# A change to a kernel

A Trainium2 kernel in Tile for eight cores. Each change is traced through the code before it is run; then its result is given, and at the end why.

## The inputs

From the reference program:

~~~python
D_MODEL = 1024
BATCH = 1
SEQ = 1024
DEPTH = 1
CTX_LEN = 256
GRID_W = 64
POOL_WIDTH = D_MODEL
POOL_GROUPS = 4
POOL_GROUP_DIM = POOL_WIDTH // POOL_GROUPS
POOL_WINDOWS = (2, 4, 8, 16)
N_HEADS = 16
QK_NOPE = 128
QK_ROPE = 64
V_DIM = 128
Q_LORA = 256
KV_LORA = 128
MLA_WIDTH = N_HEADS * V_DIM
ROPE_THETA = 10000.0
Q_BLOCK = 128
NORM_EPS = 1e-6
IN_SPLITS = (POOL_WIDTH, POOL_WIDTH, Q_LORA, KV_LORA + QK_ROPE, MLA_WIDTH, D_MODEL, D_MODEL)
IN_WIDTH = sum(IN_SPLITS)
kernel_name = "hybrid_pool_mla_prefix_dit_block"
_drawn_inputs = setup_float32
def setup_float32(seed: int = 0) -> dict:
    key = jax.random.key(0)
    ks = jax.random.split(key, 20)
    f32 = jnp.float32
    n = lambda k, shape, s: jax.random.normal(k, shape, f32) * s
    return {
        "x": n(ks[0], (BATCH, SEQ, D_MODEL), 1.0),
        "c": n(ks[1], (BATCH, D_MODEL), 1.0),
        "ctx": n(ks[2], (BATCH, CTX_LEN, D_MODEL), 1.0),
        "c_ctx": n(ks[3], (D_MODEL,), 1.0),
        "ada_w": n(ks[4], (DEPTH, D_MODEL, 3 * D_MODEL), D_MODEL ** -0.5),
        "ada_b": n(ks[5], (DEPTH, 3 * D_MODEL), 0.02),
        "norm_g": 1.0 + n(ks[6], (DEPTH, D_MODEL), 0.05),
        "w_in": n(ks[7], (DEPTH, D_MODEL, IN_WIDTH), D_MODEL ** -0.5),
        "b_gate": n(ks[8], (DEPTH, 2 * D_MODEL), 0.02),
        "w_pool": n(ks[9], (DEPTH, POOL_GROUPS, POOL_GROUP_DIM, POOL_GROUP_DIM), POOL_GROUP_DIM ** -0.5),
        "pool_scale": 1.0 + n(ks[10], (DEPTH, POOL_WIDTH), 0.1),
        "q_norm_g": 1.0 + n(ks[11], (DEPTH, Q_LORA), 0.05),
        "w_qb": n(ks[12], (DEPTH, Q_LORA, N_HEADS * (QK_NOPE + QK_ROPE)), Q_LORA ** -0.5),
        "kv_norm_g": 1.0 + n(ks[13], (DEPTH, KV_LORA), 0.05),
        "w_kvb": n(ks[14], (DEPTH, KV_LORA, N_HEADS * (QK_NOPE + V_DIM)), KV_LORA ** -0.5),
        "w_proj_pool": n(ks[15], (DEPTH, POOL_WIDTH, D_MODEL), POOL_WIDTH ** -0.5),
        "w_proj_mla": n(ks[16], (DEPTH, MLA_WIDTH, D_MODEL), MLA_WIDTH ** -0.5),
        "w_out": n(ks[17], (DEPTH, D_MODEL, D_MODEL), D_MODEL ** -0.5),
        "final_g": 1.0 + n(ks[18], (D_MODEL,), 0.05),
    }
def setup_float32(seed=0):
    import zlib
    import numpy as np
    out = dict(_drawn_inputs(seed))
    spreads = {}
    factors = {'ctx': 8.0,
     'ada_b': 4.093,
     'norm_g': 2.679,
     'b_gate': 8.0,
     'q_norm_g': 8.0,
     'kv_norm_g': 8.0}
    for name, (base, spread) in spreads.items():
        noise = np.random.default_rng([zlib.crc32(name.encode()), seed]).standard_normal(out[name].shape)
        drawn = base * np.exp(spread * noise) if base else spread * noise
        out[name] = __import__('jax').numpy.asarray(drawn.astype(out[name].dtype))
    for name, factor in factors.items():
        out[name] = (out[name] * factor).astype(out[name].dtype)
    return out
def setup_inputs():
    return {k: jnp.asarray(v).astype(jnp.bfloat16) for k, v in setup_float32(0).items()}
~~~

## The kernel

This version passes the check below. Parts that the changes do not touch are left out, as marked.

~~~python
import contextlib
import numpy as np
from concourse import mybir
import concourse.bass as bass
from concourse.libnrt import PhysicalAddress
from concourse.masks import make_identity
from concourse.replica_groups import get_dma_mask_from_physical, logical_to_physical_core_id
F32 = mybir.dt.float32
BF = mybir.dt.bfloat16
F16 = mybir.dt.float16
AF = mybir.ActivationFunctionType
ALU = mybir.AluOpType
AX = mybir.AxisListType
GROUPS = [list(range(8))]
SYNC = (mybir.DependencyClass.Sync, mybir.DependencyReason.DATA)
def input_shard_spec():
    cores = ("core_a", "core_b", "hbm")
    return {
        "ctx": (None, cores, None),
        "ada_w": (None, None, cores),
        "ada_b": (None, cores),
    }
def _tables():
    grid_w, half = 64, 32
    t_row = np.repeat(np.arange(16, dtype=np.float32), grid_w)
    t_col = np.tile(np.arange(grid_w, dtype=np.float32), 16)
# ... lines 27 to 30 left out
    sgn = np.concatenate([-np.ones(16), np.ones(16), -np.ones(16), np.ones(16)]).astype(np.float32)
    tab = np.zeros((8, 128, 1040), np.float16)
    kt = np.concatenate([cos, sin * sgn], axis=1).astype(np.float32)
    tab[:, :, 0:128] = kt.reshape(8, 128, 128)
    for r in range(8):
        c = cos[r * 128:(r + 1) * 128].T
        s = sin[r * 128:(r + 1) * 128].T
        tab[r, :, 128:256] = np.concatenate([c, c], 0)
        tab[r, :, 256:384] = np.concatenate([s, s], 0)
    rot = np.zeros((128, 128), np.float16)
    for b in range(2):
        for seg in range(2):
            o = b * 64 + seg * 32
            for j in range(16):
                rot[o + 16 + j, o + j] = -1.0
                rot[o + j, o + 16 + j] = 1.0
    tab[:, :, 384:512] = rot
    t = np.arange(1024)
    for g, w in enumerate((2, 4, 8, 16)):
        n = np.clip(t + w // 2, 0, 1024) - np.clip(t - w // 2, 0, 1024)
        tab[:, :, 512 + g * 128:640 + g * 128] = (1.0 / n).reshape(8, 1, 128)
    tab[:, :, 1024:1040] = 1.0
    tab[0, :, 1024:1032] = 0.0
    tab[7, :, 1032:1040] = 0.0
    return tab
def kernel(tc, ins, outs):
    with contextlib.ExitStack() as es:
        E = mybir.EngineType
        es.enter_context(tc.manual_schedule(engines={E.PE, E.DVE, E.Activation, E.SP, E.Pool}))
        _body(tc, ins, outs, es)
def _body(tc, ins, outs, es):
# ... lines 62 to 66 left out
    sb = es.enter_context(tc.sbuf_pool(name="sb", bufs=1))
# ... lines 68 to 73 left out
    def s_tile(shape, dt, name):
        return ps0.tile(shape, dt, name=name, tag="s")
    vec = sb.tile([16, 128], BF, name="vec")
    vec1 = sb.tile([11, 128], BF, name="vec1")
    vec2 = sb.tile([11, 128], BF, name="vec2")
    def rows(ap):
        return ap.rearrange("(k p) -> k p", p=128)
# ... lines 81 to 84 left out
    ada = wp.tile([128, 8, 384], BF, name="ada", tag="wch")
# ... lines 86 to 88 left out
    xh = sb.tile([48, 1024], BF, name="xh")
    pid = nc.sync.partition_id()
    xo = sb.tile([128, 1024], BF, name="xo")
# ... lines 92 to 96 left out
    wqkv = wp.tile([128, 8, 448], BF, name="wqkv", tag="wch")
    nc.sync.dma_start(out=wqkv[:, 0:4, :], in_=w_in[:, 0:4, 2048:2496])
    nc.sync.dma_start(out=wqkv[:, 4:6, :], in_=w_in[:, 4:6, 2048:2496])
    ones_b = sb.tile([128, 128], BF, name="ones_b")
    nc.vector.memset(ones_b[:], 1.0)
    def po_alloc(shape, dt, name):
        return psr.tile(shape, dt, name=name, tag="po")
    def sm_alloc(shape, dt, name):
        return psr.tile(shape, dt, name=name, tag="sm")
    def dummies(n):
        pdm = psr.tile([128, 128], F32, name="pdm", tag="f")
        for _ in range(n):
            nc.tensor.matmul(pdm[:], lhsT=ones_b[:], rhs=ones_b[:], start=True, stop=True, skip_group_check=True)
    dummies(26)
    idb = sb.tile([128, 128], BF, name="idb")
    make_identity(nc, idb[:])
    mhalf = sb.tile([128, 4], F32, name="mhalf")
    nc.gpsimd.memset(mhalf[:], -0.5)
    warm = sb.tile([128, 1], F32, name="warm")
    nc.scalar.activation(warm[:], mhalf[:, 0:1], AF.Tanh)
    idh = sb.tile([128, 128], F16, name="idh")
    nc.vector.tensor_copy(idh[:], idb[:])
    st = sb.tile([128, 8], F32, name="st")
    nc.vector.memset(st[:], 1.0)
    s3 = sb.tile([128, 4], F32, name="s3")
    nc.vector.memset(s3[:], 1.0)
    ones_h = sb.tile([128, 128], F16, name="ones_h")
# ... lines 124 to 127 left out
    qrp = sb.tile([128, 16, 128], F16, name="qrp")
    cka = sb.tile([128, 10, 129], F16, name="cka")
    nc.gpsimd.memset(qrp[:], 0.0)
    nc.gpsimd.memset(cka[:, :, 128:129], 1.0)
    krx = sb.tile([128, 8, 128], F16, name="krx")
    nc.vector.memset(krx[64:128], 0.0)
    def rsqrt(dst, src, eps=1e-6):
        nc.gpsimd.tensor_scalar(src, src, eps, None, ALU.add)
        nc.gpsimd.tensor_tensor(dst, src, mhalf[:, 0:1], ALU.pow)
    pv = s_tile([128, 16], BF, "pv")
    nc.tensor.transpose(pv[:], vec[:], idb[0:16, 0:16])
    vc = sb.tile([128, 16], F32, name="vc")
    nc.vector.tensor_copy(vc[:], pv[:])
    th = sb.tile([128, 16], F32, name="th")
    nc.scalar.activation(th[:], vc[:], AF.Tanh, scale=0.5)
    nc.vector.tensor_scalar(th[:], th[:], 0.5, 0.5, ALU.mult, ALU.add)
    sc = sb.tile([128, 2, 8], F16, name="sc")
    nc.vector.tensor_tensor(sc[:].rearrange("p a k -> p (a k)"), th[:], vc[:], ALU.mult)
    dummies(8)
    pv1 = s_tile([128, 11], BF, "pv1")
    nc.tensor.transpose(pv1[:], vec1[:], idb[0:11, 0:11])
    vc1 = sb.tile([128, 11], F32, name="vc1")
    nc.vector.tensor_copy(vc1[:], pv1[:])
    pa = s_tile([128, 3, 2], F32, "pa")
    for hh in range(2):
        for i in range(3):
# ... lines 154 to 157 left out
    adm = sb.tile([128, 3, 2], F32, name="adm")
    junk = sb.tile([128, 1024], BF, name="junk")
    junk2 = sb.tile([128, 1024], BF, name="junk2")
    nc.vector.scalar_tensor_tensor(junk2[:, 0:512], xo[:, 0:512], 1.0 / 1024, xo[:, 0:512], ALU.mult, ALU.mult, accum_out=st[:, 4:5])
    adm_i = nc.vector.tensor_tensor(adm[:], pa[:], vc1[:, 8:11].unsqueeze(2).to_broadcast([128, 3, 2]), ALU.add)
    pv2 = s_tile([128, 11], BF, "pv2")
    nc.tensor.transpose(pv2[:], vec2[:], idb[0:11, 0:11])
    vc2 = sb.tile([128, 11], F32, name="vc2")
    ps_half = sb.tile([128, 8], F32, name="ps_half")
    nc.scalar.activation(junk[:, 512:1024], xo[:, 512:1024], AF.Square, scale=1.0 / 32, accum_out=st[:, 0:1])
    adg = sb.tile([128, 8, 6], F32, name="adg")
    with tc.collective(replica_groups=GROUPS, shared_outs=[adg[:]], sems=1) as cc:
        inc = cc.remote_dma_broadcast_einops(adg[:], adm[:].rearrange("p a b -> p (a b)"),
                                             remote_sem=cc.sems[0], repeat="R p f -> S p R f")
        nc.scalar.activation(junk2[0:48, 512:1024], xh[:, 512:1024], AF.Square, scale=1.0 / 32, accum_out=st[0:48, 1:2])
        nc.scalar.copy(vc2[:], pv2[:])
        nc.vector.scalar_tensor_tensor(st[:, 0:1], st[:, 0:1], 1e-6, st[:, 4:5], ALU.add, ALU.add)
        nc.gpsimd.tensor_tensor(st[:, 2:3], st[:, 0:1], mhalf[:, 0:1], ALU.pow)
        nc.vector.scalar_tensor_tensor(junk[0:48, 0:512], xh[:, 0:512], 1.0 / 1024, xh[:, 0:512], ALU.mult, ALU.mult, accum_out=st[0:48, 5:6])
        nc.vector.scalar_tensor_tensor(st[0:48, 1:2], st[0:48, 1:2], 1e-6, st[0:48, 5:6], ALU.add, ALU.add)
        nc.gpsimd.tensor_tensor(st[:, 3:4], st[:, 1:2], mhalf[:, 0:1], ALU.pow)
        cc.wait_inc(cc.sems[0], inc, acquire=[adg[:]])
    av = adg[:].rearrange("p r (i w) -> p (r i) w", w=2)
    dgh = sb.tile([48, 48], F16, name="dgh")
    dgx = sb.tile([128, 128], F16, name="dgx")
    nc.vector.tensor_scalar(dgx[:], idh[:], st[:, 2:3], None, ALU.mult)
    AB = sb.tile([128, 2, 8, 2], F32, name="AB")
    nc.vector.scalar_tensor_tensor(AB[:, 0], av[:, 8:16, :], 1.0,
                                   vc1[:, 0:8].unsqueeze(2).to_broadcast([128, 8, 2]), ALU.add, ALU.mult)
    nc.vector.tensor_copy(AB[:, 1], av[:, 0:8, :])
    pxo = []
    for ks in (range(4), range(4, 8)):
        t = s_tile([128, 4, 128], F32, "pxo")
        for n, k in enumerate(ks):
            nc.tensor.matmul(t[:, n, :], lhsT=xo[:, k * 128:(k + 1) * 128], rhs=dgx[:], start=True, stop=True)
            pxo.append(t[:, n, :])
    def held(dma, src):
        tc.add_manual_dep(dma.ins, src.ins.name, mybir.DependencyInfo(*SYNC), reason="exchange goes first")
    held(nc.sync.dma_start(out=wqkv[:, 6:8, :], in_=w_in[:, 6:8, 2048:2496]), adm_i)
    tab = sb.tile([128, 1040], F16, name="tab")
    tab_src = d_tab[bass.ds(pid, 1)].rearrange("r p t -> (r p) t")
    nc.sync.dma_start(out=tab[:, 0:512], in_=tab_src[:, 0:512])
    wqbt, wkvt = [], []
    for g in range(4):
        t = sb.tile([128, 2, 768], BF, name=f"wqb{g}")
        wqbt.append(t)
        t = sb.tile([128, 1024], BF, name=f"wkv{g}")
        wkvt.append(t)
    def load_g0():
        nc.sync.dma_start(out=wqbt[0][:], in_=w_qb[:, :, 0:768])
        nc.sync.dma_start(out=wkvt[0][:], in_=ins["w_kvb"][0][:, 0:1024])
    def load_g(g, after=None):
        d1 = nc.sync.dma_start(out=wqbt[g][:], in_=w_qb[:, :, g * 768:(g + 1) * 768])
        d2 = nc.sync.dma_start(out=wkvt[g][:], in_=ins["w_kvb"][0][:, g * 1024:(g + 1) * 1024])
        if after is not None:
            held(d1, after)
    W = {}
    def load_w(nm, col, k0, dst=None, between=None):
        t = dst if dst is not None else wp.tile([128, 8, 512], BF, name="wch", tag="wch")
        src = ins[nm][0].rearrange("(k p) c -> p k c", p=128)[:, k0:k0 + 8, col:col + 512]
        for hh in range(2):
            nc.sync.dma_start(out=t[:, hh * 4:(hh + 1) * 4, :], in_=src[:, hh * 4:(hh + 1) * 4, :])
            if hh == 0 and between is not None:
                between()
        W[(nm, col, k0)] = t
    load_w("w_in", 2496, 0, between=load_g0)
    qan = sb.tile([128, 256], F16, name="qan")
    qaT = sb.tile([128, 2, 128], F16, name="qaT")
    qnT = sb.tile([128, 16, 128], F16, name="qnT", tag="A")
    qtT = sb.tile([128, 16, 128], F16, name="qtT")
    wkT = sb.tile([128, 16, 128], BF, name="wkT", tag="G")
    wqr = sb.tile([128, 2, 16, 64], BF, name="wqr", tag="B")
    qraw = sb.tile([128, 8, 128], F16, name="qraw", tag="D")
    rtmp = sb.tile([128, 8, 128], F16, name="rtmp", tag="E")
    ctmp = sb.tile([128, 8, 128], F16, name="ctmp", tag="F")
    bg = sb.tile([16, 128], BF, name="bg")
    bgT = sb.tile([128, 16], F32, name="bgT")
    rot_t = tab[:, 384:512]
    def q0(g, j0=0, j1=4):
        hs = slice(g * 4 + j0, g * 4 + j1)
        for k in range(2):
            nc.gpsimd.tensor_copy(wqr[:, k, hs], wqbt[g][:, k, j0 * 192:j1 * 192].rearrange("p (h c) -> p h c", c=192)[:, :, 128:192])
    def qA(g, alloc, copy, js=range(4)):
        n = len(js)
        pw = alloc([128, n, 128], BF, "pw")
        for i, j in enumerate(js):
            nc.tensor.transpose(pw[:, i, :], wkvt[g][:, j * 256:j * 256 + 128], idb[:])
        copy(wkT[:, g * 4 + js[0]:g * 4 + js[0] + n, :], pw[:])
    scratch, scratch_rd, deferred = [], [], []
    def qB(g, alloc, copy, js=range(4)):
        pn = alloc([128, len(js), 128], F32, "pn")
        for n, j in enumerate(js):
            for k in range(2):
                m = nc.tensor.matmul(pn[:, n, :], lhsT=wqbt[g][:, k, j * 192:j * 192 + 128], rhs=qaT[:, k, :],
                                 start=(k == 0), stop=(k == 1))
                scratch.append(m.ins)
        scratch_rd.append(copy(qnT[:, g * 4 + js[0]:g * 4 + js[-1] + 1, :], pn[:]))
    def qC(g, alloc, copy, js=range(2)):
        pr = alloc([128, len(js), 128], F32, "pr")
        for n, j in enumerate(js):
            for k in range(2):
                m = nc.tensor.matmul(pr[:, n, :], lhsT=wqr[:, k, g * 4 + 2 * j:g * 4 + 2 * j + 2, :].rearrange("p a c -> p (a c)"),
                                 rhs=qaT[:, k, :], start=(k == 0), stop=(k == 1))
                scratch.append(m.ins)
        scratch_rd.append(copy(qraw[:, g * 2 + js[0]:g * 2 + js[-1] + 1, :], pr[:]))
    def gscale(o, i):
        nc.scalar.activation(o, i, AF.Copy, scale=vc2[:, 2:3])
    def gscaled(o, i):
        deferred.append(lambda: gscale(o, i))
    def qD(g, alloc, copy, js=range(4)):
        pt = alloc([128, len(js), 128], F32, "pt")
        for n, j in enumerate(js):
            h = g * 4 + j
            nc.tensor.matmul(pt[:, n, :], lhsT=wkT[:, h, :], rhs=qnT[:, h, :], start=True, stop=True)
        copy(qtT[:, g * 4 + js[0]:g * 4 + js[-1] + 1, :], pt[:])
    def qE(g, alloc, act, js=range(2), defer=None):
        n = len(js)
        gs = slice(g * 2 + js[0], g * 2 + js[-1] + 1)
        prr = alloc([128, n, 128], F32, "prr")
        nc.tensor.matmul(prr[:], lhsT=rot_t, rhs=qraw[:, gs, :], start=True, stop=True)
        cosb = tab[:, 128:256].unsqueeze(1).to_broadcast([128, n, 128])
        sinb = tab[:, 256:384].unsqueeze(1).to_broadcast([128, n, 128])
        eng = nc.gpsimd if act else nc.vector
        eng.tensor_tensor(ctmp[:, gs, :], qraw[:, gs, :], cosb, ALU.mult)
        def fin_rope():
            if act:
                nc.scalar.copy(rtmp[:, gs, :], prr[:])
                eng.tensor_tensor(rtmp[:, gs, :], rtmp[:, gs, :], sinb, ALU.mult)
            else:
                eng.tensor_tensor(rtmp[:, gs, :], prr[:], sinb, ALU.mult)
            qv = qrp[:].rearrange("p (a two) t -> p a two t", two=2)
            eng.tensor_tensor(qv[0:64, gs, 0, :], ctmp[0:64, gs, :], rtmp[0:64, gs, :], ALU.add)
            eng.tensor_tensor(qv[0:64, gs, 1, :], ctmp[64:128, gs, :], rtmp[64:128, gs, :], ALU.add)
        if defer is None:
            fin_rope()
        else:
            defer.append(fin_rope)
    kx = sb.tile([128, 8, 128], F16, name="kx")
    kcr = sb.tile([128, 8, 64], F16, name="kcr")
    with tc.collective(replica_groups=GROUPS, shared_outs=[krx[:], kx[:], kcr[:], cka[:]], sems=4) as cc:
        gh = sb.tile([128, 8], F16, name="gh")
        nc.gpsimd.tensor_scalar(gh[:], av[:, 16:24, 0], 0.5, None, ALU.mult)
        hx = sb.tile([128, 8, 176], F16, name="hx")
        tmpc = sb.tile([128, 8, 48], F32, name="tmpc")
        pay = sb.tile([128, 256], F16, name="pay")
        payc = sb.tile([32, 256], F16, name="payc")
        nc.vector.tensor_scalar(dgh[:], idh[0:48, 0:48], st[0:48, 3:4], None, ALU.mult)
        pxh = s_tile([128, 8, 48], F32, "pxh")
        for k in range(8):
            nc.tensor.matmul(pxh[:, k, :], lhsT=xh[:, k * 128:(k + 1) * 128], rhs=dgh[:], start=True, stop=True)
        for k in range(4):
            nc.vector.tensor_scalar(hx[:, k, 8:136], pxo[k], AB[:, 0, k, 0:1], AB[:, 1, k, 0:1], ALU.mult, ALU.add)
        nc.vector.tensor_tensor(tmpc[:, :, 0:32], pxh[:, :, 0:32], AB[:, 0, :, 1:2].to_broadcast([128, 8, 32]), ALU.mult)
        nc.vector.tensor_tensor(hx[:, :, 144:176], tmpc[:, :, 0:32], AB[:, 1, :, 1:2].to_broadcast([128, 8, 32]), ALU.add)
        for k in range(4, 8):
            nc.scalar.activation(hx[:, k, 8:136], pxo[k], AF.Identity, bias=AB[:, 1, k, 0:1], scale=AB[:, 0, k, 0:1])
        pq = s_tile([128, 192], F32, "pq")
        pqq = s_tile([128, 256], F32, "pqq")
        pc = s_tile([32, 192], F32, "pc")
        order = (0, 4, 1, 5, 2, 6, 3, 7)
        for n, k in enumerate(order):
            nc.tensor.matmul(pq[:], lhsT=hx[:, k, 8:136], rhs=wqkv[:, k, 256:448], start=(n == 0), stop=(n == 7))
            nc.tensor.matmul(pqq[:], lhsT=hx[:, k, 8:136], rhs=wqkv[:, k, 0:256], start=(n == 0), stop=(n == 7))
        for kc in range(8):
            nc.tensor.matmul(pc[:], lhsT=hx[:, kc, 144:176], rhs=wqkv[:, kc, 256:448], start=(kc == 0), stop=(kc == 7))
        g0 = psr.tile([128, 4, 128], F32, name="pg", tag="f")
        g0_todo = [(k, j) for k in range(8) for j in range(4)]
        def gate0(n):
            for k, j in g0_todo[:n]:
                nc.tensor.matmul(g0[:, j, :], lhsT=W[("w_in", 2496, 0)][:, k, j * 128:(j + 1) * 128], rhs=hx[:, k, 8:136],
                                 start=(k == 0 and j == 0), stop=(k == 7), skip_group_check=True)
            del g0_todo[:n]
        r3 = sb.tile([128, 3], F32, name="r3")
        def addeps(n, p=128):
            nc.vector.tensor_scalar(s3[0:p, n:n + 1], s3[0:p, n:n + 1], 1e-6, None, ALU.add)
        def powr(n, p=128):
            nc.gpsimd.tensor_tensor(r3[0:p, n:n + 1], s3[0:p, n:n + 1], mhalf[0:p, 0:1], ALU.pow)
        nc.vector.memset(pay[:, 192:256], 0.0)
        nc.vector.memset(payc[:, 192:256], 0.0)
        nc.scalar.activation(junk[:, 0:128], pq[:, 0:128], AF.Square, scale=128 ** -0.5, accum_out=s3[:, 0:1])
        nc.scalar.activation(junk[:, 0:256], pqq[:], AF.Square, scale=1.0 / 16, accum_out=s3[:, 2:3])
        t1 = sb.tile([128, 64], F32, name="t1")
        t2 = sb.tile([128, 64], F32, name="t2")
        kv4 = pq[:, 128:192].rearrange("p (s h j) -> p s h j", s=2, h=2)
        sn4 = tab[:, 64:128].rearrange("p (s h j) -> p s h j", s=2, h=2)
        t24 = t2[:].rearrange("p (s h j) -> p s h j", s=2, h=2)
        nc.vector.tensor_tensor(t1[:], pq[:, 128:192], tab[:, 0:64], ALU.mult)
        addeps(0)
        powr(0)
        nc.vector.tensor_tensor(t24[:, :, 0, :], kv4[:, :, 1, :], sn4[:, :, 0, :], ALU.mult)
        nc.vector.tensor_tensor(t24[:, :, 1, :], kv4[:, :, 0, :], sn4[:, :, 1, :], ALU.mult)
        addeps(2)
        powr(2)
        nc.vector.tensor_tensor(pay[:, 128:192], t1[:], t2[:], ALU.add)
        nc.scalar.copy(pay[:, 0:128], pq[:, 0:128])
        nc.scalar.copy(qan[:], pqq[:])
        nc.scalar.activation(junk[0:32, 0:128], pc[:, 0:128], AF.Square, scale=128 ** -0.5, accum_out=s3[0:32, 1:2])
        ppr = s_tile([128, 128], F32, "ppr")
        gate0(4)
        nc.tensor.matmul(ppr[:], lhsT=pay[:, 128:256], rhs=idh[:], start=True, stop=True)
        gate0(4)
        mineR = sb.tile([64, 128], F16, name="mineR")
        nc.scalar.copy(mineR[:], ppr[0:64, :])
        inc0 = cc.remote_dma_broadcast_einops(krx[0:64], mineR[:], remote_sem=cc.sems[0], repeat="R p f -> S p R f")
        dgk = sb.tile([128, 128], F16, name="dgk")
        nc.vector.tensor_scalar(dgk[:], idh[:], r3[:, 0:1], None, ALU.mult)
        addeps(1, 32)
        powr(1, 32)
        q0(0)
        ppt = s_tile([128, 128], F32, "ppt")
        nc.tensor.matmul(ppt[:], lhsT=pay[:, 0:128], rhs=dgk[:], start=True, stop=True)
        dgq = sb.tile([128, 128], F16, name="dgq")
        nc.scalar.activation(dgq[:], idh[:], AF.Copy, scale=r3[:, 2:3])
        nc.scalar.copy(payc[:, 0:192], pc[:])
        mineL = sb.tile([128, 128], F16, name="mineL")
        nc.vector.tensor_copy(mineL[:], ppt[:])
        payN = sb.tile([128, 128], F16, name="payN")
        nc.vector.tensor_scalar(payN[:], pay[:, 0:128], r3[:, 0:1], None, ALU.mult)
        inc1 = cc.remote_dma_broadcast_einops(kx[:], mineL[:], remote_sem=cc.sems[1], repeat="R p f -> S p R f")
        gate0(8)
        pqa = s_tile([128, 2, 128], F32, "pqa")
        for j in range(2):
            nc.tensor.matmul(pqa[:, j, :], lhsT=qan[:, j * 128:(j + 1) * 128], rhs=dgq[:], start=True, stop=True)
        dgc = sb.tile([32, 32], F16, name="dgc")
        nc.vector.tensor_scalar(dgc[:], idh[0:32, 0:32], r3[0:32, 1:2], None, ALU.mult)
        nc.vector.tensor_tensor(qaT[:], pqa[:], vc2[:, 0:2].unsqueeze(2).to_broadcast([128, 2, 128]), ALU.mult)
        ppc = s_tile([128, 64], F32, "ppc")
        nc.tensor.matmul(ppc[:, 32:64], lhsT=payc[:, 128:256], rhs=idh[0:32, 0:32], start=True, stop=True)
        nc.tensor.matmul(ppc[:, 0:32], lhsT=payc[:, 0:128], rhs=dgc[:], start=True, stop=True)
        mineC = sb.tile([128, 64], F16, name="mineC")
        mineC_i = nc.scalar.copy(mineC[:], ppc[:])
        qA(0, sm_alloc, nc.vector.tensor_copy)
        inc2 = cc.remote_dma_broadcast_einops(kcr[:], mineC[:], remote_sem=cc.sems[2], repeat="R p f -> S p R f")
        inc3 = cc.remote_dma_broadcast_einops(cka[:, 0:8, 0:128], payN[:], remote_sem=cc.sems[3], repeat="R p f -> S p R f")
        qB(0, s_tile, nc.scalar.copy, (0, 1))
        qC(0, s_tile, nc.vector.tensor_copy, (0,))
        pgt = po_alloc([8, 128], F16, "pgt")
        nc.tensor.transpose(pgt[:], gh[:], idh[:])
        gr = sb.tile([8, 128], F16, name="gr")
        nc.scalar.copy(gr[:], pgt[:])
        gate0(4)
        qD(0, s_tile, gscale, (0,))
        qD(0, s_tile, gscale, (1,))
        qE(0, s_tile, False, (0,))
        nc.vector.tensor_tensor(tmpc[:, :, 32:48], pxh[:, :, 32:48], AB[:, 0, :, 0:1].to_broadcast([128, 8, 16]), ALU.mult)
        nc.vector.tensor_scalar(ps_half[:], vc2[:, 3:11], 0.5, None, ALU.mult)
        qB(0, po_alloc, nc.scalar.copy, (2, 3))
        qC(0, sm_alloc, nc.vector.tensor_copy, (1,))
        load_g(1, mineC_i)
        q0(1)
        cc.wait_inc(cc.sems[0], inc0, acquire=[krx[:]])
        cc.wait_inc(cc.sems[1], inc1, acquire=[kx[:]])
        cc.wait_inc(cc.sems[2], inc2, acquire=[kcr[:]])
        cc.wait_inc(cc.sems[3], inc3, acquire=[cka[:, 0:8, 0:128]])
    load_w("w_in", 3008, 0)
    nc.sync.dma_start(out=tab[:, 512:1040], in_=tab_src[:, 512:1040])
    nc.sync.dma_start(out=bg[:], in_=ins["b_gate"].rearrange("a (k p) -> (a k) p", p=128))
    load_w("w_in", 0, 0)
    load_g(2)
    load_w("w_in", 512, 0)
    load_w("w_in", 3520, 0)
    load_g(3)
    dram = es.enter_context(tc.tile_pool(name="dram", bufs=1, space=bass.MemoryType.DRAM))
    gd = dram.tile([8, 128], F16, name="gd")
    nc.sync.dma_start(out=gd[:], in_=gr[:])
    load_w("w_in", 1024, 0)
    wpool = sb.tile([128, 4, 2, 256], BF, name="wpool")
    nc.sync.dma_start(out=wpool[:], in_=ins["w_pool"][0].rearrange("g (k p) d -> p g k d", p=128))
    load_w("w_in", 1536, 0)
    load_w("w_in", 4032, 0)
    load_w("w_in", 4544, 0)
    fgb = sb.tile([128, 1024], BF, name="fgb")
    nc.sync.dma_start(out=fgb[:], in_=ins["final_g"].rearrange("(a d) -> a d", a=1).to_broadcast([128, 1024]))
    gbc = sb.tile([128, 1024], F16, name="gbc")
    nc.sync.dma_start(out=gbc[:], in_=gd[:].rearrange("r p -> (r p)").unsqueeze(0).to_broadcast([128, 1024]))
    wo = [sb.tile([128, 8, 512], BF, name=f"wo{i}") for i in range(2)]
    load_w("w_out", 0, 0, dst=wo[0])
    load_w("w_in", 5056, 0)
    load_w("w_in", 5568, 0)
    load_w("w_out", 512, 0, dst=wo[1])
    load_w("w_in", 6080, 0)
    for i in range(2):
        load_w("w_proj_pool", 512 * i, 0)
    for k0 in range(2):
        for i in range(2):
            load_w("w_proj_mla", 512 * i, 8 * k0)
    kcx = sb.tile([128, 2, 2, 128], F16, name="kcx")
    for a in range(2):
        nc.scalar.copy(kcx[:, a].rearrange("p b t -> p (b t)").rearrange("p (r t) -> p r t", t=32),
                       kcr[:, :, a * 32:(a + 1) * 32])
    def key(a, kt):
        return (kx, krx)[a][:, kt, :] if kt < 8 else kcx[:, a, kt - 8, :]
    es0.close()
    psS = es.enter_context(tc.psum_pool(name="psS", bufs=1, reuse_waits="tile"))
    S = psS.tile([128, 2, 10, 128], F32, name="S")
    Sbank = S[:].rearrange("p a k q -> p (a k q)")
    zT = sb.tile([128, 16, 128], BF, name="zT")
    gm2 = sb.tile([128, 16, 128], BF, name="gm2")
    gp2 = sb.tile([128, 8, 128], BF, name="gp2")
    H = {}
    s0_ins, s1_ins = [], []
    def scores(h, after4=None, kts=None):
        for kt in kts or (range(10) if h % 2 == 0 else (2, 3, 4, 5, 6, 7, 8, 9, 0, 1)):
            shared = (kt >= 8) if h % 2 == 0 else (kt < 2)
            if after4 is not None and kt == (5, 7)[h % 2]:
                after4()
            for a, q in enumerate((qtT, qrp)):
                m = nc.tensor.matmul(S[:, h % 2, kt, :], lhsT=key(a, kt), rhs=q[:, h, :], start=(a == 0), stop=(a == 1), skip_group_check=True)
                if h == 0:
                    s0_ins.append(m.ins)
                else:
                    if kts:
                        s1_ins.append(m.ins)
                    for n in (("dsub1",) if shared else ("dmax", "dsub0", "dsub1")):
                        if n in H[h - 1]:
                            tc.declare_no_dep(m.ins, H[h - 1][n].ins, reason="other banks")
    def d_max(h):
        mx = at.tile([128, 128], BF, name="mx", tag="mx")
        d = nc.vector.tensor_reduce(mx[:], S[:, h % 2].rearrange("p k q -> p q k"), axis=AX.X, op=ALU.max)
        H[h] = dict(mx=mx, dmax=d)
        return d
    def p_maxT(h):
        pm = psr.tile([128, 128], BF, name="pm", tag="sm")
        nc.tensor.transpose(pm[:], H[h]["mx"][:], idb[:])
        H[h]["pm"] = pm
    def d_maxT(h):
        pm = H[h]["pm"]
        nm = at.tile([128, 1], BF, name="nm", tag="nm")
        nc.vector.reduce_max(nm[:], pm[:], axis=AX.X)
        H[h]["nm"] = nm
    def p_bcast(h):
        pb = psr.tile([128, 128], F32, name="pb", tag="sm")
        nc.tensor.matmul(pb[:], lhsT=H[h]["nm"][:].to_broadcast([128, 128]), rhs=idb[:], start=True, stop=True)
        mbc = at.tile([128, 128], F32, name="mbc", tag="mbc")
        nc.scalar.copy(mbc[:], pb[:])
        H[h]["pb"] = mbc
    def d_sub(h):
        sx = at.tile([128, 10, 128], F32, name="sx", tag="sx")
        parts = (slice(8, 10), slice(0, 8)) if h % 2 == 0 else (slice(0, 2), slice(2, 10))
        for n, b in enumerate(parts):
            nb = b.stop - b.start
            d = nc.vector.tensor_tensor(sx[:, b, :], S[:, h % 2, b, :], H[h]["pb"][:].unsqueeze(1).to_broadcast([128, nb, 128]), ALU.subtract)
            H[h][f"dsub{n}"] = d
            if h == 15:
                for m in pm_ins:
                    tc.declare_no_dep(d.ins, m.ins, reason="other banks")
            if h == 0:
                for m in s1_ins + scratch + [r.ins for r in scratch_rd]:
                    tc.declare_no_dep(d.ins, m, reason="other banks")
        H[h]["sx"] = sx
    def a_exp(h):
        P = at.tile([128, 10, 128], BF, name="P", tag="P")
        nc.scalar.activation(P[:], H[h]["sx"][:], AF.Exp, scale=192 ** -0.5)
        H[h]["P"] = P
    def p_pv(h, mid=None, at_kt=0):
        po = psr.tile([128, 129], F32, name="po", tag="po")
        for kt in range(10):
            if mid is not None and kt == at_kt:
                mid()
            nc.tensor.matmul(po[:], lhsT=H[h]["P"][:, kt, :], rhs=cka[:, kt, :], start=(kt == 0), stop=(kt == 9))
        H[h]["po"] = po
    def d_rcp(h):
        ri = at.tile([128, 1], F32, name="ri", tag="ri")
        nc.vector.reciprocal(ri[:], H[h]["po"][:, 128:129])
        H[h]["ri"] = ri
    def a_oc(h):
        ri = H[h]["ri"]
        oc = at.tile([128, 128], F16, name="oc", tag="oc")
        nc.scalar.activation(oc[:], H[h]["po"][:, 0:128], AF.Copy, scale=ri[:])
        H[h]["oc"] = oc
    def p_oT(h):
        poT = psr.tile([128, 128], F16, name="poT", tag="po")
        nc.tensor.transpose(poT[:], H[h]["oc"][:], idh[:])
        H[h]["poT"] = poT
    def a_oT(h):
        poT = H[h]["poT"]
        ocT = at.tile([128, 128], F16, name="ocT", tag="ocT")
        gscale(ocT[:], poT[:])
        H[h]["ocT"] = ocT
    def p_wv(h):
        pz = psr.tile([128, 128], F32, name="pz", tag="po")
        g, j = h // 4, h % 4
        nc.tensor.matmul(pz[:], lhsT=wkvt[g][:, j * 256 + 128:j * 256 + 256], rhs=H[h]["ocT"][:], start=True, stop=True)
        H[h]["pz"] = pz
    def d_z(h):
        nc.vector.scalar_tensor_tensor(zT[:, h, :], H[h]["pz"][:], 0.5, gm2[:, h, :], ALU.mult, ALU.mult)
    def f_alloc(shape, dt, name):
        return psr.tile(shape, dt, name=name, tag="f")
    def gate_evac(p, dst, a, n):
        tg = at.tile([128, 4, 128], F16, name="tg", tag="tg")
        xg = at.tile([128, 4, 128], F16, name="xg", tag="xg")
        nc.scalar.activation(tg[:, 0:n], p, AF.Tanh, scale=0.5)
        nc.scalar.copy(xg[:, 0:n], p)
        nc.gpsimd.tensor_tensor(tg[:, 0:n], tg[:, 0:n], xg[:, 0:n], ALU.mult)
        if dst is gp2:
            nc.gpsimd.tensor_tensor(tg[:, 0:n], tg[:, 0:n], xg[:, 0:n], ALU.add)
            nc.gpsimd.tensor_tensor(dst[:, a:a + n, :], tg[:, 0:n],
                                    ps_half[:, a:a + n].unsqueeze(2).to_broadcast([128, n, 128]), ALU.mult)
        else:
            nc.gpsimd.tensor_tensor(dst[:, a:a + n, :], tg[:, 0:n], xg[:, 0:n], ALU.add)
    def f_gate(dst, base, g, part=None, kouter=False, js=range(4)):
        w = W[("w_in", base, 0)]
        box = {} if part is None else {"p": part}
        def mm(j, k):
            def go():
                if not box:
                    box["p"] = f_alloc([128, 4, 128], F32, "pg")
                nc.tensor.matmul(box["p"][:, j, :], lhsT=w[:, k, j * 128:(j + 1) * 128], rhs=hx[:, k, 8:136],
                                 start=(k == 0 and (j == 0 or not kouter)), stop=(k == 7), skip_group_check=kouter)
            return go
        def evac():
            gate_evac(box["p"][:, js[0]:js[-1] + 1, :], dst, g * 4 + js[0], len(js))
# ... lines 570 to 574 left out
    uT = sb.tile([128, 8, 144], F32, name="uT")
    dT = sb.tile([128, 8, 128], F16, name="dT")
    zpT = sb.tile([128, 8, 128], BF, name="zpT")
    def pool_part(g):
        src = uT[:, 2 * g:2 * g + 2, :]
        width = 144
        for lv in range(g + 1):
            step = 1 << lv
            dst = a1.tile([128, 2, 144], F32, name=f"pl{lv % 2}", tag=f"pl{lv % 2}")
            width -= step
            nc.gpsimd.tensor_tensor(dst[:, :, 0:width], src[:, :, 0:width], src[:, :, step:step + width], ALU.add)
            src = dst
        o = 8 - (1 << g)
        m = a1.tile([128, 2, 128], F32, name="plm", tag="plm")
        cb = tab[:, 512 + g * 128:640 + g * 128].unsqueeze(1).to_broadcast([128, 2, 128])
        nc.gpsimd.tensor_tensor(m[:], src[:, :, o:o + 128], cb, ALU.mult)
        nc.gpsimd.tensor_tensor(dT[:, 2 * g:2 * g + 2, :], m[:], uT[:, 2 * g:2 * g + 2, 8:136], ALU.subtract)
    def f_u(tiles, extra=None):
        box = {}
        def alloc():
            if not box:
                t = f_alloc([128, 512], F32, "pu")
                box["p"] = t[:, 0:len(tiles) * 144].rearrange("p (n t) -> p n t", t=144)
                box["g"] = t[:, 384:512]
        def mm(n, ct, k):
            def go():
                alloc()
                w = W[("w_in", 512 * (ct // 4), 0)]
                c0 = (ct % 4) * 128
                nc.tensor.matmul(box["p"][:, n, :], lhsT=w[:, k, c0:c0 + 128], rhs=hx[:, k, 0:144],
                                 start=(k == 0), stop=(k == 7))
            return go
        def mmg(k):
            def go():
                alloc()
                dst, base, g, j = extra
                nc.tensor.matmul(box["g"], lhsT=W[("w_in", base, 0)][:, k, j * 128:(j + 1) * 128], rhs=hx[:, k, 8:136],
                                 start=(k == 0), stop=(k == 7))
            return go
        def evac():
            nc.scalar.copy(uT[:, tiles[0]:tiles[-1] + 1, :], box["p"])
            if extra is not None:
                dst, base, g, j = extra
                gate_evac(box["g"].unsqueeze(1), dst, g * 4 + j, 1)
            for g in range(4):
                if 2 * g + 1 in tiles:
                    pool_part(g)
        mms = [mm(n, ct, k) for n, ct in enumerate(tiles) for k in range(8)]
        return mms + ([mmg(k) for k in range(8)] if extra is not None else []), evac
    def f_pool(hf):
        box = {}
        def mm(j, k):
            def go():
                if not box:
                    box["p"] = psr.tile([128, 4, 128], F32, name="pp", tag="sm")
                g, e = (hf * 4 + j) // 2, j % 2
                nc.tensor.matmul(box["p"][:, j, :], lhsT=wpool[:, g, k, e * 128:(e + 1) * 128], rhs=dT[:, 2 * g + k, :],
                                 start=(k == 0), stop=(k == 1))
            return go
        def evac():
            tp = a1.tile([128, 4, 128], F32, name="tp", tag="tp")
            nc.scalar.copy(tp[:], box["p"][:])
            for e in range(0, 4, 2):
                a = hf * 4 + e
                nc.gpsimd.tensor_tensor(zpT[:, a:a + 2, :], tp[:, e:e + 2, :], gp2[:, a:a + 2, :], ALU.mult)
        return [mm(j, k) for j in range(4) for k in range(2)], evac
    late = {}
    def lazy(name, shape, dt, tag):
        if name not in late:
            late[name] = sb.tile(shape, dt, name=name, tag=tag)
        return late[name]
    def f_m(i):
        w = W[("w_in", 4544 + 512 * i, 0)]
        box = {}
        def mm(j, k):
            def go():
                if not box:
                    box["p"] = f_alloc([128, 4, 128], F32, "pmg")
                nc.tensor.matmul(box["p"][:, j, :], lhsT=w[:, k, j * 128:(j + 1) * 128], rhs=hx[:, k, 8:136], start=(k == 0), stop=(k == 7))
            return go
        def evac():
            thm = lazy("thm", [128, 4, 512], F16, "A")
            for j in range(4):
                nc.scalar.activation(thm[:, i, j * 128:(j + 1) * 128], box["p"][:, j, :], AF.Tanh, scale=0.5, bias=bgT[:, i * 4 + j:i * 4 + j + 1])
        return [mm(j, k) for j in range(4) for k in range(8)], evac
    def f_pp(i, kouter=False):
        w = W[("w_proj_pool", 512 * i, 0)]
        box = {}
        def mm(j, k):
            def go():
                if not box:
                    box["p"] = f_alloc([128, 4, 128], F32, "py")
                nc.tensor.matmul(box["p"][:, j, :], lhsT=w[:, k, j * 128:(j + 1) * 128], rhs=zpT[:, k, :],
                                 start=(k == 0 and (j == 0 or not kouter)), stop=(k == 7), skip_group_check=kouter)
            return go
        def evac():
            mgp = lazy("mgp", [128, 2, 512], BF, "B")
            yp = a1.tile([128, 512], F32, name="yp", tag="tp")
            yt = a1.tile([128, 512], F32, name="yt", tag="yt")
            nc.scalar.copy(yp[:], box["p"][:].rearrange("p a t -> p (a t)"))
            nc.gpsimd.tensor_tensor(yt[:], late["thm"][:, i, :], yp[:], ALU.mult)
            nc.gpsimd.tensor_tensor(mgp[:, i, :], yt[:], yp[:], ALU.add)
        return [mm(j, k) for k in range(8) for j in range(4)] if kouter else [mm(j, k) for j in range(4) for k in range(8)], evac
    def CPd(o, i):
        deferred.append(lambda: nc.scalar.copy(o, i))
    def qp(fn, g, alloc=sm_alloc):
        return [lambda: fn(g, alloc, gscaled if fn is qD else CPd)], None
    def qe(g, alloc=sm_alloc):
        return [lambda: qE(g, alloc, True, defer=deferred)], None
    def q2(f1, f2):
        def go():
            t = sm_alloc([128, 4, 128], F32, "ec")
            f1(lambda shape, dt, name: t[:, 0:2].bitcast(BF).rearrange("p a (b t) -> p (a b) t", t=128) if dt == BF else t[:, 0:2])
            f2(lambda *a: t[:, 2:4])
        return [go], None
    def gate_bias(al):
        pbg = al()[:, 0, :].bitcast(BF)[:, 0:16]
        nc.tensor.transpose(pbg, bg[:], idb[0:16, 0:16])
        deferred.append(lambda: nc.scalar.activation(bgT[:], pbg, AF.Copy, scale=0.5))
    CP = nc.scalar.copy
    fillers = {
        0: [f_gate(gm2, 2496, 0, g0)],
        1: [f_gate(gm2, 3008, 1, None, True), qe(1, po_alloc)],
        2: [f_u([0, 1, 2]), q2(lambda al: qA(1, al, CPd), gate_bias)],
        3: [f_u([3, 4, 5]), qp(qD, 1)],
        4: [f_u([6, 7], (gm2, 3520, 2, 0)), q2(lambda al: qA(2, al, CPd), lambda al: qC(2, al, CPd))],
        5: [f_gate(gm2, 3520, 2, js=(1, 2, 3)), qp(qB, 2)],
        6: [f_gate(gp2, 1024, 0), q2(lambda al: qA(3, al, CPd), lambda al: qE(2, al, True, defer=deferred))],
        7: [f_gate(gp2, 1536, 1), qp(qD, 2)],
        8: [f_gate(gm2, 4032, 3), qp(qB, 3)],
        9: [f_m(0), qp(qD, 3)],
        10: [f_m(1), qp(qC, 3)],
        11: [f_m(2), qe(3)],
        12: [f_m(3), f_pool(0)],
        13: [f_pp(0, True), f_pool(1)],
        14: [f_pp(1)],
    }
    def fgroup(s, i):
        fs = fillers.get(s, [])
        if i == 0:
            return fs[0] if fs else ([], None)
        return [f for x in fs[1:] for f in x[0]], [x[1] for x in fs[1:] if x[1] is not None]
    pm_ins = []
    def pm_mm(hs, js=range(8)):
        for h in hs:
            for j in js:
                w = W[("w_proj_mla", 512 * (j // 4), 8 * (h // 8))]
                m = nc.tensor.matmul(Sbank[:, j * 128:(j + 1) * 128], lhsT=w[:, h % 8, (j % 4) * 128:(j % 4 + 1) * 128],
                                     rhs=zT[:, h, :], start=(h == 0 and j % 4 == 0), stop=(h == 15), skip_group_check=True)
                pm_ins.append(m)
                for d in ("dmax", "dsub0", "dsub1"):
                    if d in H.get(15, {}):
                        tc.declare_no_dep(m.ins, H[15][d].ins, reason="other banks")
    def ctx_rows(alloc):
        pk = alloc([128, 2, 128], F16, "pk")
        for j in range(2):
            nc.tensor.transpose(pk[:, j, :], key(0, 8 + j), idh[:])
        nc.scalar.copy(cka[:, 8:10, 0:128], pk[:])
    def s_scratch(b):
        return lambda shape, dt, name: Sbank[:, b * 512:b * 512 + shape[1] * 128].rearrange("p (j t) -> p j t", t=128)
    scores(0)
    dm0 = d_max(0)
    qE(0, po_alloc, True, (1,))
    qD(0, sm_alloc, gscale, (2, 3))
    gate0(6)
    del scratch[:], scratch_rd[:]
    qB(1, s_scratch(3), CP)
    qC(1, s_scratch(4), CP)
    rb, rc = (r.ins for r in scratch_rd)
    for m in scratch:
        tc.declare_no_dep(m, dm0.ins, reason="other banks")
    for r in (rb, rc):
        for m in s0_ins + [dm0.ins]:
            tc.declare_no_dep(r, m, reason="other banks")
    for m in scratch[8:]:
        tc.declare_no_dep(rb, m, reason="other banks")
        tc.declare_no_dep(m, rb, reason="other banks")
    for m in scratch[:8]:
        tc.declare_no_dep(rc, m, reason="other banks")
    p_maxT(0)
    d_maxT(0)
    gate0(len(g0_todo))
    p_bcast(0)
    fillers[0][0][1]()
    mb = tab[:, 1024:1040].unsqueeze(1).to_broadcast([128, 8, 16])
    nc.gpsimd.tensor_tensor(tmpc[:, :, 32:48], tmpc[:, :, 32:48], AB[:, 1, :, 0:1].to_broadcast([128, 8, 16]), ALU.add)
    nc.gpsimd.tensor_tensor(hx[:, :, 0:8], tmpc[:, :, 32:40], mb[:, :, 0:8], ALU.mult)
    nc.gpsimd.tensor_tensor(hx[:, :, 136:144], tmpc[:, :, 40:48], mb[:, :, 8:16], ALU.mult)
    scores(1, None, (2, 3, 4, 5, 6, 7, 8, 9))
    ctx_rows(sm_alloc)
    d_sub(0)
    pieces = [(0, 512), (512, 768), (768, 1024)]
    py2 = [None] * 3
    def residual(n):
        c0, c1 = pieces[n]
        py2[n] = psr.tile([128, c1 - c0], F32, name="pw2", tag=("f", "sm", "po")[n])
        nc.tensor.matmul(py2[n][:], lhsT=idb[:], rhs=xo[:, c0:c1], start=True, stop=False)
    pend = None
    for s in range(1, 16):
        mm0, ev0 = fgroup(s, 0)
        mm1, ev1 = fgroup(s, 1)
        def early():
            if s >= 2:
                for f in mm1:
                    f()
                p_oT(s - 2)
                a_oT(s - 2)
        if s == 3:
            q0(2)
        if pend is not None:
            pend()
        scores(s, early, (0, 1) if s == 1 else None)
        if s == 1:
            for f in mm0[:8]:
                f()
            del mm0[:8]
            for f in mm1:
                f()
            a_exp(0)
        for f in deferred + ev1:
            f()
        del deferred[:]
        if s > 1:
            a_exp(s - 1)
        na = len(mm0) if s == 1 or len(mm0) <= 24 else min(26, len(mm0) - 3)
        nb = min(na + 3, len(mm0))
        for f in mm0[:5]:
            f()
        if 2 <= s < 15:
            p_wv(s - 2)
        for f in mm0[5:na]:
            f()
        if s == 15:
            residual(0)
            pm_mm((0,))
            p_wv(13)
            pm_mm((1,))
            pm_mm((2,), range(6))
        d = d_max(s)
        if s == 15:
            for m in pm_ins:
                tc.declare_no_dep(d.ins, m.ins, reason="other banks")
        if 2 <= s:
            d_z(s - 2)
        p_maxT(s)
        d_maxT(s)
        for f in mm0[na:nb]:
            f()
        if s == 15:
            pm_mm((2,), range(6, 8))
        p_pv(s - 1, lambda: p_bcast(s), 6 if nb > na else 8)
        d_rcp(s - 1)
        if 1 <= s:
# ... lines 828 to 839 left out
        if s in (9, 11, 13, 15):
            n = (9, 11, 13, 15).index(s)
            i, kk = n // 2, (n % 2) * 4
            nc.gpsimd.tensor_tensor(wo[i][:, kk:kk + 4, :], wo[i][:, kk:kk + 4, :],
                                    gbc[:, i * 512:(i + 1) * 512].unsqueeze(1).to_broadcast([128, 4, 512]), ALU.mult)
        pend = ev0
    fall = [wp.tile([128, 8, 512], BF, name="fall", tag="wch") for _ in range(2)]
# ... lines 847 to 866 left out
    mgT = sb.tile([128, 8, 128], BF, name="mgT", tag="E")
    mgf = mgT[:].rearrange("p a t -> p (a t)")
    thm, mgp = late["thm"], late["mgp"]
    sf = sb.tile([128, 5], F32, name="sf")
    reads = []
    def merge(q):
        sl = slice((q % 2) * 256, (q % 2) * 256 + 256)
        tm = at.tile([128, 256], BF, name="tm", tag="tm")
        reads.append(nc.vector.scalar_tensor_tensor(tm[:], thm[:, 2 + q // 2, sl], 1.0, Sbank[:, q * 256:(q + 1) * 256], ALU.add, ALU.mult))
        nc.vector.tensor_tensor(mgf[:, q * 256:(q + 1) * 256], tm[:], mgp[:, q // 2, sl], ALU.add)
    pm_mm((15,), range(4))
    merge(0)
# ... lines 879 to 886 left out
    def wo_mm(n, ks):
        c0, c1 = pieces[n]
        for k in ks:
            nc.tensor.matmul(py2[n][:], lhsT=mgT[:, k, :], rhs=wo[c0 // 512][:, k, c0 % 512:c0 % 512 + c1 - c0], start=False, stop=(k == 7))
# ... lines 891 to 895 left out
    yf = sb.tile([128, 1024], F32, name="yf")
    fin = sb.tile([128, 1024], BF, name="fin", tag="F")
    for n, (c0, c1) in enumerate(pieces):
        nc.scalar.activation(junk[:, c0:c1], py2[n][:], AF.Square, scale=1.0 / 32, accum_out=sf[:, n:n + 1])
        if n == 1:
            nc.vector.scalar_tensor_tensor(sf[:, 3:4], sf[:, 0:1], 1e-6, sf[:, 1:2], ALU.add, ALU.add)
        if n == 2:
            nc.vector.tensor_tensor(sf[:, 2:3], sf[:, 2:3], sf[:, 3:4], ALU.add)
        nc.vector.tensor_tensor(yf[:, c0:c1], py2[n][:], fgb[:, c0:c1], ALU.mult)
    nc.gpsimd.tensor_tensor(sf[:, 4:5], sf[:, 2:3], mhalf[:, 0:1], ALU.pow)
# ... lines 906 to 908 left out
    def land(rank, n):
        c0, c1 = cols[n]
        return one[:, c0:c1] if rank == 1 else dst[n][:, rank, :]
    def parcel(rank, n):
        return next(i for i, (rs, ns) in enumerate(parcels) if rank in rs and n in ns)
# ... lines 914 to 935 left out
    def store(r0, r1, n, c0, c1):
        nc.sync.dma_start(out=ov[:, r0:r1, n * 512 + c0:n * 512 + c1], in_=fall[n][:, r0:r1, c0:c1])
# ... lines 938 to 949 left out
~~~

## The check

Each version is built for the chip and then run in the instruction-level simulator with its race detector on. The run must end, and the outputs must be finite and agree with the reference within bounds. A version can fail by a data race, a semaphore race, a deadlock, NaN or inf, wrong values, a read of memory that it has not written, or a refusal by the build. The simulator fills memory that was never written with NaN and refuses most reads of bytes that still belong to an earlier tile. Tile gives a tile its slot at its first write; tiles of one tag take their slots in the order in which the code first writes them, while other ready work may be reordered; a deadlock over slots is found when the kernel is built.

## Change 1, to the kernel above

~~~diff
--- before.py
+++ after.py
@@ -386,20 +386,19 @@
         nc.tensor.matmul(ppc[:, 0:32], lhsT=payc[:, 0:128], rhs=dgc[:], start=True, stop=True)
         mineC = sb.tile([128, 64], F16, name="mineC")
         mineC_i = nc.scalar.copy(mineC[:], ppc[:])
+        pgt = po_alloc([8, 128], F16, "pgt")
+        nc.tensor.transpose(pgt[:], gh[:], idh[:])
+        gr = sb.tile([8, 128], F16, name="gr")
+        nc.scalar.copy(gr[:], pgt[:])
         qA(0, sm_alloc, nc.vector.tensor_copy)
+        nc.vector.tensor_tensor(tmpc[:, :, 32:48], pxh[:, :, 32:48], AB[:, 0, :, 0:1].to_broadcast([128, 8, 16]), ALU.mult)
         inc2 = cc.remote_dma_broadcast_einops(kcr[:], mineC[:], remote_sem=cc.sems[2], repeat="R p f -> S p R f")
         inc3 = cc.remote_dma_broadcast_einops(cka[:, 0:8, 0:128], payN[:], remote_sem=cc.sems[3], repeat="R p f -> S p R f")
         qB(0, s_tile, nc.scalar.copy, (0, 1))
         qC(0, s_tile, nc.vector.tensor_copy, (0,))
-        pgt = po_alloc([8, 128], F16, "pgt")
-        nc.tensor.transpose(pgt[:], gh[:], idh[:])
-        gr = sb.tile([8, 128], F16, name="gr")
-        nc.scalar.copy(gr[:], pgt[:])
-        gate0(4)
-        qD(0, s_tile, gscale, (0,))
-        qD(0, s_tile, gscale, (1,))
+        gate0(2)
+        qD(0, s_tile, gscale, (0, 1))
         qE(0, s_tile, False, (0,))
-        nc.vector.tensor_tensor(tmpc[:, :, 32:48], pxh[:, :, 32:48], AB[:, 0, :, 0:1].to_broadcast([128, 8, 16]), ALU.mult)
         nc.vector.tensor_scalar(ps_half[:], vc2[:, 3:11], 0.5, None, ALU.mult)
         qB(0, po_alloc, nc.scalar.copy, (2, 3))
         qC(0, sm_alloc, nc.vector.tensor_copy, (1,))
@@ -409,6 +408,10 @@
         cc.wait_inc(cc.sems[1], inc1, acquire=[kx[:]])
         cc.wait_inc(cc.sems[2], inc2, acquire=[kcr[:]])
         cc.wait_inc(cc.sems[3], inc3, acquire=[cka[:, 0:8, 0:128]])
+    mb = tab[:, 1024:1040].unsqueeze(1).to_broadcast([128, 8, 16])
+    nc.gpsimd.tensor_tensor(tmpc[:, :, 32:48], tmpc[:, :, 32:48], AB[:, 1, :, 0:1].to_broadcast([128, 8, 16]), ALU.add)
+    nc.gpsimd.tensor_tensor(hx[:, :, 0:8], tmpc[:, :, 32:40], mb[:, :, 0:8], ALU.mult)
+    nc.gpsimd.tensor_tensor(hx[:, :, 136:144], tmpc[:, :, 40:48], mb[:, :, 8:16], ALU.mult)
     load_w("w_in", 3008, 0)
     nc.sync.dma_start(out=tab[:, 512:1040], in_=tab_src[:, 512:1040])
     nc.sync.dma_start(out=bg[:], in_=ins["b_gate"].rearrange("a (k p) -> (a k) p", p=128))
@@ -756,10 +759,6 @@
     gate0(len(g0_todo))
     p_bcast(0)
     fillers[0][0][1]()
-    mb = tab[:, 1024:1040].unsqueeze(1).to_broadcast([128, 8, 16])
-    nc.gpsimd.tensor_tensor(tmpc[:, :, 32:48], tmpc[:, :, 32:48], AB[:, 1, :, 0:1].to_broadcast([128, 8, 16]), ALU.add)
-    nc.gpsimd.tensor_tensor(hx[:, :, 0:8], tmpc[:, :, 32:40], mb[:, :, 0:8], ALU.mult)
-    nc.gpsimd.tensor_tensor(hx[:, :, 136:144], tmpc[:, :, 40:48], mb[:, :, 8:16], ALU.mult)
     scores(1, None, (2, 3, 4, 5, 6, 7, 8, 9))
     ctx_rows(sm_alloc)
     d_sub(0)
~~~

### Trace

1. The hunks, in the diff's order.
   - Hunk 1a: `pgt` (psr tag "po", [8,128] F16), its transpose, and `gr` with its ScalarE copy move ahead of `qA(0, ...)`.
   - Hunk 1b: the VectorE multiply into `tmpc[:, :, 32:48]` from `pxh[:, :, 32:48]` (tag "s") moves to just after `qA(0)`.
   - Hunk 1c: `gate0(4)` becomes `gate0(2)`. Two one-head `qD` calls become one with `(0, 1)`, taking one "s" tile of [128,2,128] F32.
   - Hunks 2 and 3: the view `mb` of `tab[:, 1024:1040]` and three Pool instructions on `tmpc`, `AB`, `hx` and `mb` move from after `fillers[0][0][1]()` to just after the four `cc.wait_inc` lines. There they stand before `load_w("w_in", 3008, 0)`.

2. Hunk 1a. Are the inputs of the transpose ready? `gh` is written on Pool by `nc.gpsimd.tensor_scalar(gh[:], av[:, 16:24, 0], 0.5, ...)` at the head of the collective, and `idh` much earlier. The F16 transpose output has a 128-element row, which is 256 bytes in one bank. The order of first writes of "po" remains `pgt`, then `pn` of `qB(0, po_alloc, ...)`. `gr` is next read by the later DMA to `gd`. The move holds.

3. Hunk 1b. `pxh` is filled by eight matmuls; each row is 8 x 48 x 4 = 1536 bytes, inside one bank. The multiply has one PSUM tensor input and one SBUF tensor input (`AB`), and its F32 output goes to SBUF, all legal for VectorE. Could it hold an "s" slot longer? The last read of `pxh` was after `qE(0, s_tile, False, (0,))` and now precedes `qB(0, s_tile, ...)`, so that slot is released sooner. No new wait cycle follows from it.

4. Hunk 1c, the gate count. `g0_todo` has 8 x 4 = 32 entries. Calls before the change: 4, 4, 8, 4, 6, then 6 remaining. Now: 4, 4, 8, 2, 6, then `gate0(len(g0_todo))` issues 8. The first entry is (0,0), so only it has `start=True`, in the first call. The last is (7,3). All 32 are issued once, before `fillers[0][0][1]()` evacuates `g0`.

5. Hunk 1c, `qD(0, s_tile, gscale, (0, 1))`. It needs `qnT` heads 0 and 1, from `qB(0, s_tile, nc.scalar.copy, (0, 1))`, and `wkT` heads 0 and 1, from `qA(0)`. `pt` takes 2 x 512 = 1024 bytes. Each head is one closed start-and-stop matmul into disjoint columns, so the second start clears bits that no open group needs. The copy writes `qtT[:, 0:2, :]`, the same two heads as before.

6. Hunk 2, first Pool instruction. It reads and writes `tmpc[:, :, 32:48]`, whose writer is now the earlier VectorE multiply, and reads `AB[:, 1, :, 0:1]`, written before the collective. All operands are in SBUF, so Pool may run it, and Tile orders the two engines.

7. Hunk 2, second instruction: `nc.gpsimd.tensor_tensor(hx[:, :, 0:8], tmpc[:, :, 32:40], mb[:, :, 0:8], ALU.mult)`. Who writes `tab` columns 1024 to 1031 before it? `tab = sb.tile([128, 1040], F16, name="tab")` is followed by `nc.sync.dma_start(out=tab[:, 0:512], in_=tab_src[:, 0:512])`, covering columns 0 to 511 only. The other load is `nc.sync.dma_start(out=tab[:, 512:1040], in_=tab_src[:, 512:1040])`. In the new text that line comes after the Pool reads, behind `load_w("w_in", 3008, 0)`. No left-out part lies between the creation of `tab` and these reads, and the helper bodies there only read `tab`.

8. Could the later DMA still supply the bytes? Tile derives dependencies from the order in which the code traces accesses. A read traced before the write becomes a write-after-read edge: the DMA waits for Pool, not Pool for the DMA. That excludes a race and excludes luck with timing. The read meets unwritten bytes on every schedule. The third instruction, on `mb[:, :, 8:16]`, meets columns 1032 to 1039 the same way.

9. What follows if execution continues? The fill is NaN, so `hx[:, :, 0:8]` and `hx[:, :, 136:144]` become NaN. `f_u` uses `hx[:, k, 0:144]` as its moving operand, and `uT` carries NaN into the pool branch. That is the consequence; the unwritten read comes first.

10. Does the added DMA wait close a cycle? Pool reaches the moved code after `q0(1)`, which needs `load_g(1, mineC_i)`, issued on SP earlier. For its data the second `tab` load waits only for the Pool reads. No cycle shows.

11. Weighing: hunk 1 and the gate recount hold. The moved mask reads precede the only load of `tab[:, 1024:1040]`, a certain fault on every schedule. The forecast is a read of never-written memory, with NaN in `hx` as its downstream sign and the nearest alternative label.

Verdict before the run: it reads memory that it has not written, or goes out of bounds (chance of passing: 2 in 100).

### Result

The version read memory that it had not written, or went out of bounds.

~~~text
concourse.bass_interp.WorkerFailure: Worker process crashed during simulation: 1 (exit code 1), 2 (exit code 1), 4 (exit code 1), 5 (exit code 1), 8 (exit code 1)
Worker 1 raised RuntimeError: Attempt to read data for sbuf tensor tab_298 (id: 37) accessed memory that's uninitialized
(The other workers' errors are in this exception's `raised`, and on stderr.)
~~~

## Trying a fix

Step 7 found this fault: `tab_298` (id: 37) is `tab`, whose columns 1024 to 1039 the moved `mb` reads consume before their load. Issuing that load ahead of them keeps the early Pool work and puts no weight load before it on SP.

~~~diff
--- before.py
+++ after.py
@@ -409,4 +409,5 @@
         cc.wait_inc(cc.sems[2], inc2, acquire=[kcr[:]])
         cc.wait_inc(cc.sems[3], inc3, acquire=[cka[:, 0:8, 0:128]])
+    nc.sync.dma_start(out=tab[:, 512:1040], in_=tab_src[:, 512:1040])
     mb = tab[:, 1024:1040].unsqueeze(1).to_broadcast([128, 8, 16])
     nc.gpsimd.tensor_tensor(tmpc[:, :, 32:48], tmpc[:, :, 32:48], AB[:, 1, :, 0:1].to_broadcast([128, 8, 16]), ALU.add)
@@ -414,5 +415,4 @@
     nc.gpsimd.tensor_tensor(hx[:, :, 136:144], tmpc[:, :, 40:48], mb[:, :, 8:16], ALU.mult)
     load_w("w_in", 3008, 0)
-    nc.sync.dma_start(out=tab[:, 512:1040], in_=tab_src[:, 512:1040])
     nc.sync.dma_start(out=bg[:], in_=ins["b_gate"].rearrange("a (k p) -> (a k) p", p=128))
     load_w("w_in", 0, 0)
~~~

The load is now traced first, so both mask reads wait for it. Its columns 512 to 1039 are disjoint from every earlier `tab` read, and `tab` needs no new slot. On SP it follows only `load_g(1, mineC_i)`, whose wait does not depend on the moved Pool lines. The 32 gate matmuls stay complete. The remaining risk is a fault in hunk 1 that the crash hid, or one resting on left-out lines; both look small. Chance of passing: 91 in 100.

The patched version passed the check.

The pass confirms that loading the upper columns first cures the fault; it was not run on a chip. The early Pool work and hunk 1 stay, untested alone. Given up is the order in which `load_w("w_in", 3008, 0)` preceded this `tab` load. The patch puts no further weight load before this one on SP, but weight loads do stand before it there, and "follows only" is false: `load_g(1, mineC_i)` issues two weight loads, and `load_w("w_in", 2496, 0, between=load_g0)` is earlier still.

## Why change 1 failed

The rule comes from how Tile derives dependencies from the code's order: a write traced after a read waits for that read and cannot feed it. Before the change, the mask reads stood after `fillers[0][0][1]()`, behind the load of the upper columns in the code, so Pool waited for that DMA.

On a chip (not run) the same order would multiply the sequence-halo columns of `hx` by whatever SBUF held, and `f_u` reads `hx[:, k, 0:144]`, so the pool branch would be harmed too.

The trace in hindsight. The forecast was right. Step 7 decided it, matching the columns of `mb` against the two `tab` loads; step 8 closed the escape through timing. Recounted: the gate calls issue 4+4+8+2+6 = 24 of 32, leaving 8; `pxh` rows are 1536 bytes; `pt` takes 1024. The patched version keeps hunk 1 and the early Pool instructions, and its pass bears out steps 2 to 6 together in the simulator, though no run tested one alone. The NaN of step 9 was not reached: the checker stopped at the read. Step 9 rested on `f_u`, whose matmul line is printed.

To carry over. When reads of a slice of a tile are moved earlier in a Tile kernel, or a write of it later, find the writes that fill the bytes read, by DMA or by an engine, and check that they still precede the reads in the code. A write to other columns of the same tile does not count.
